# A change to a kernel

A Trainium2 kernel in raw Bass. Each change is traced through the code before it is run; then its result is given, and at the end why.

## The inputs

From the reference program:

~~~python
D_MODEL = 1024
BATCH = 1
SEQ = 512
DEPTH = 1
DEC_BATCH = 8
DEC_SEQ = 4
PAST_LEN = 2048
PAGE_SIZE = 128
D_MIX = D_MODEL
NSA_WIDTH = D_MIX // 2
GM_WIDTH = D_MIX - NSA_WIDTH
HEAD_DIM = 64
N_HEADS = NSA_WIDTH // HEAD_DIM
N_KV = 2
HPG = N_HEADS // N_KV
KV_WIDTH = N_KV * HEAD_DIM
L_BLK = 64
N_SEL = 16
WINDOW = 512
WIN_QBLK = 128
SEL_QBLK = 16
CMP_HIDDEN = 2 * HEAD_DIM
GM_DIM = 64
GM_GROUPS = GM_WIDTH // GM_DIM
CHUNK = 128
N_EGROUPS = 4
EXPERTS_PER_GROUP = 4
N_EXPERTS = N_EGROUPS * EXPERTS_PER_GROUP
TOP_K = 2
EXPERT_HIDDEN = 512
N_PROJ = NSA_WIDTH + 6 * KV_WIDTH + 3 * N_HEADS + 2 * GM_WIDTH
EPS = 1e-6
NEG_INF = -1e30
kernel_name = 'hymba_gmlp_nsa_hmoe_step'
~~~

The reference program's inputs, by name, type and shape:

~~~text
x_prompt: float32 [1, 512, 1024]
x_sample: float32 [8, 4, 1024]
cache_cmp_kv: float32 [1, 160, 128, 2, 2, 64]
cache_sel_kv: float32 [1, 160, 128, 2, 2, 64]
state_win_kv: float32 [1, 8, 512, 2, 2, 64]
page_table: int32 [8, 16]
norm1_g: float32 [1, 1024]
w_in: float32 [1, 1024, 2328]
pe_cmp: float32 [1, 2, 64, 64]
w_cmp1: float32 [1, 2, 4096, 128]
w_cmp2: float32 [1, 2, 128, 64]
gm_ln_g: float32 [1, 8, 64]
gm_ln_b: float32 [1, 8, 64]
w_spatial: float32 [1, 8, 128, 128]
b_spatial: float32 [1, 8, 128]
out_norm_g: float32 [1, 1024]
w_out: float32 [1, 1024, 1024]
norm2_g: float32 [1, 1024]
w_router_group: float32 [1, 1024, 4]
b_router_group: float32 [1, 4]
w_router_expert: float32 [1, 1024, 16]
b_router_expert: float32 [1, 16]
w_gate_e: float32 [1, 16, 1024, 512]
w_up_e: float32 [1, 16, 1024, 512]
w_down_e: float32 [1, 16, 512, 1024]
final_norm_g: float32 [1024]
~~~

## The kernel

This version passes the check below. Parts that the changes do not touch are left out, as marked.

~~~python
from contextlib import ExitStack
import numpy as np
import concourse.bass as bass
from concourse import mybir
F32 = mybir.dt.float32
I32 = mybir.dt.int32
U32 = mybir.dt.uint32
ALU = mybir.AluOpType
ACT = mybir.ActivationFunctionType
AX = mybir.AxisListType.X
P = 128
D = 1024
KD = D // P
SEQ = 512
NB, NT = 8, 4
NS = NB * NT
TOK = SEQ + NS
PT = SEQ // P
TILES = PT + 1
ROWS = [P] * PT + [NS]
# ... lines 21 to 28 left out
W = 512
# ... lines 30 to 63 left out
C_ID, C_ONE, C_TRI, C_IE = 0, 128, 256, 384
# ... lines 65 to 136 left out
def hybrid_layer(nc, t, o):
    scratch_h2 = nc.dram_tensor("h2_rows", (TOK, D), F32, kind="Internal").ap()
    scratch_x3 = nc.dram_tensor("x3_rows", (TOK + CAP, D), F32, kind="Internal").ap()
    with ExitStack() as ctx:
# ... lines 141 to 143 left out
        def sem(name):
            if name not in sems:
                sems[name] = ctx.enter_context(nc.semaphore(name))
            return sems[name]
# ... lines 148 to 152 left out
        kvn = sb("kvn", [P, TILES, W])
        ugr = sb("ugr", [P, TILES * W])
        vnr = sb("vnr", [P, TILES * W])
        tabs = sb("tabs", [P, 4096])
# ... lines 157 to 162 left out
        vcp = sb("vcp", [P, W])
# ... lines 164 to 166 left out
        vec = sb("vec", [P, 3 * KD])
        pages = sb("pages", [1, P], I32)
        small = sb("small", [P, 160])
# ... lines 170 to 184 left out
        pb = [ps[:, i, :] for i in range(8)]
        ident = cst[:, C_ID:C_ID + P]
# ... lines 187 to 202 left out
        lng = tabs[:, 0:512]
        lnb = tabs[:, 512:1024]
        wst = tabs[:, 1024:2048].rearrange("p (g n) -> p g n", g=GM)
        lsq = tabs[:, 2048:2560]
        wss = tabs[0:NS, 2560:2816].rearrange("p (g n) -> p g n", g=GM)
        bst = tabs[:, 2816:2824]
        bss = tabs[0:NS, 2824:2832]
        lst = tabs[:, 2832:2872]
# ... lines 211 to 218 left out
        prob = [tabs[:, 1024 * k:1024 * (k + 1)].rearrange("p (g n) -> p g n", g=G) for k in range(3)]
        pts = [xr[:, 3072 + 1024 * k:4096 + 1024 * k].rearrange("p (g n) -> p g n", g=G) for k in range(2)]
        xc = rt[:, 224:352]
        distance = tabs[:, 3072:3584]
        oT = [tabs[:, 3584:4096], xr[:, 2048:2560]]
        pair_scaled = xr[:, 2560:3072]
# ... lines 225 to 231 stand in the diff
        br = work[:, 2208:2228]
        wrg = work[:, 2240:2496].rearrange("p (c n) -> p c n", c=KD)
        brg = work[:, 2496:2520]
        quarter_sum = work[:, 2520:2544]
# ... lines 236 to 238 left out
        xe = [ugr[:, 1024 * k:1024 * (k + 1)] for k in range(2)]
        xeT = [vnr[:, 1024 * k:1024 * (k + 1)].rearrange("p (c n) -> p c n", c=KD) for k in range(2)]
# ... lines 241 to 257 left out
        up_slots = (ring[:, 5, :], ring[:, 3, :], tabs[:, :])
# ... lines 259 to 284 left out
        gf = [buf[:, PT * W:TILES * W] for buf in (ugr, vnr)]
        pt_quarters = x2[:, PT, 0:256]
        gf_quarters = x2[:, PT, 256:512]
        same_row = x2[:, PT, 512:512 + P]
        four_units = x2[:, PT, 768:768 + NS]
        SQUARED = (0, 1, PT, 2, 3)
        y_last = tabs[:, 1024:2048]
        token_row = work[:, 0:TOK]
        rows_of_last = cst[:, C_SL:C_SL + TOK]
        down_slots = ([ring[:, 0, D * f:D * f + D] for f in range(FE)], [ring[:, 1, D * f:D * f + D] for f in range(FE)],
                      [work[:, D:2 * D], work[:, 2 * D:3 * D], xr[:, SLOT:SLOT + D], cst[:, C_HS:C_HS + D]])
# ... lines 296 to 307 left out
        def after(eng, name, value):
            if not isinstance(value, int) or value > 0:
                eng.wait_ge(sem(name), value)
# ... lines 311 to 365 left out
        ORDER = (0, 1, 2, PT, 3)
        block = ctx.enter_context(nc.Block())
        @block.sync
        def _(sp):
            def load(dst, src, name):
                sp.dma_start(dst, src).then_inc(sem(name), 16)
# ... lines 372 to 376 left out
            load(vec[:, 0:KD], t["g1"], "g1_in")
# ... lines 378 to 384 left out
            load(vec[:, KD:2 * KD], t["gout"], "pe_in")
            load(pe[:, :, :], t["pe"], "pe_in")
            load(w2[:, :, :], t["w2"], "pe_in")
            load(g2w, t["g2"].to_broadcast([32, D]), "pe_in")
# ... lines 389 to 392 left out
            load(lng, t["ln_g"].to_broadcast([P, 512]), "gm_in")
            load(lnb, t["ln_b"].to_broadcast([P, 512]), "gm_in")
            load(tabs[:, 1024:2048], t["ws_t"], "gm_in")
            load(tabs[0:NS, 2560:2816], t["ws_s"], "gm_in")
# ... lines 397 to 427 left out
            def x_rows(i, name):
                load(x2[0:ROWS[i], i, :], t["x"][i * P:i * P + ROWS[i], :], name)
# ... lines 430 to 443 left out
            w_out(0)
            sp.wait_ge(sem("samp_pv"), 2)
            w_out(1)
            sp.wait_ge(sem("attn_done"), 1)
            for i in range(2, TILES):
# ... lines 449 to 455 stand in the diff
                    return t[name][e]
                return t[name][bass.ds(e, 1), :, :].rearrange("o p n -> (o p) n")
            def gate(e, n, par, turn):
                after(sp, "g_mm", n)
                load(ring[:, WG[par], :], slab("w_gate", e), "wg_in%d" % par)
            def gate_in_turn(e, n):
                after(sp, "g_mm", n - 2)
                load(gate_slots[n % 3], slab("w_gate", e), "wg_in%d" % (n % 3))
            def up(e, n, par, turn):
                after(sp, "u_mm", n)
                load(ring[:, WU[par], :], slab("w_up", e), "wu_in%d" % par)
            def up_in_turn(e, n):
# ... lines 468 to 474 left out
                after(sp, "u_mm", {2: 0, 3: 0, 4: 1}.get(n, n - 2))
# ... lines 476 to 483 left out
            def down(e, n, par, turn):
                after(sp, "y_mm", 2 * n)
# ... lines 486 to 488 left out
            for n in range(FIXED):
                load(ring[:, n, :], slab("w_down", n), "wd_in%d" % n)
            sp.wait_ge(sem("osamp_mm"), 1)
            up_in_turn(1, 1)
# ... lines 493 to 499 stand in the diff
            def expert_of(n):
                return sp.value_load(expert_at[0:1, n - FIXED:n - FIXED + 1], min_val=0, max_val=E - 1)
            placed = {FIXED: expert_of(FIXED)}
            sp.wait_ge(sem("xe_in0"), 16)
            gate_in_turn(placed[2], 2)
            sp.wait_ge(sem("logit_mm"), 2 * TILES - 1)
            for k in range(2):
                sp.wait_ge(sem("h2_out%d" % k), 16 * (3 - k))
# ... lines 508 to 512 left out
            def down_in_turn(n):
                after(sp, "y_mm", 2 * n - 4)
                if n == E - 1:
                    for f in range(FE):
                        load(down_slots[n % 3][f], slab("w_down", placed[n])[:, D * f:D * f + D], "wd_last%d" % f)
# ... lines 518 to 521 left out
                for f in range(FE - 1 if n == FIXED else 0, FE):
                    if n == FIXED:
                        sp.wait_ge(sem("u_mm"), 2)
                    load(down_slots[2][f], slab("w_down", placed[n])[:, D * f:D * f + D], "wd_in2")
            for n in range(FIXED + 1, E):
                if n == E - 1:
                    down_in_turn(n - 1)
                if n == FIXED + 2:
# ... lines 530 to 532 left out
                    for f in range(FE - 1):
                        load(down_slots[2][f], slab("w_down", placed[FIXED])[:, D * f:D * f + D], "wd_in2")
# ... lines 535 to 548 left out
            for i in (2, 0, 1, 3):
                load(x2[:, i, :], scratch_x3[i * P:i * P + P, :], "x3_in%d" % i)
            sp.wait_ge(sem("y_mm"), 2 * E - 2)
            load(pt_quarters, scratch_x3[SEQ:TOK, :].rearrange("p (q n) -> q p n", q=4), "vectors_in")
            load(gf_quarters, t["gf"].rearrange("o (q n) -> q o n", q=4).to_broadcast([4, NS, 256]), "vectors_in")
            for i in NORM_ORDER[0:TILES - 2]:
                sp.wait_ge(sem("out_ready"), NORMED[i] + 1)
                sp.dma_start(o[0][i * P:(i + 1) * P, :], x2[:, i, :]).then_inc(sem("stored"), 16)
            i = NORM_ORDER[TILES - 1]
            for n in range(2):
                sp.wait_ge(sem("out_ready"), TILES + n)
                sp.dma_start(o[0][i * P:(i + 1) * P, W * n:W * n + W], x2[:, i, W * n:W * n + W]).then_inc(sem("stored"), 16)
            sp.wait_ge(sem("stored"), 16 * (TILES + 4))
        @block.tensor
        def _(te):
            def mm(out, lhsT, rhs, start=True, stop=True):
                return nc.tensor.matmul(out, lhsT, rhs, start=start, stop=stop)
            def position_bias():
# ... lines 567 to 569 left out
                for k in range(KD):
                    nc.tensor.transpose(pb[7][:, 128 + 32 * k:160 + 32 * k], g2w[:, P * k:P * k + P], ident[0:32, 0:32])
# ... lines 572 to 631 left out
            def turned(n):
                nb, i = divmod(n, TILES)
                rows = ROWS[i]
# ... lines 635 to 639 left out
                for m in range(turn[nb]):
# ... lines 641 to 646 left out
                    ins = nc.tensor.transpose(bank[:, 128 * m:128 * m + rows], src, ident[0:rows, 0:rows])
                ins.then_inc(sem("turned"), 1)
            def small_scores(hf):
# ... lines 650 to 653 left out
                after(te, "samp_o", hf)
# ... lines 655 to 668 left out
            def importance(hf):
# ... lines 670 to 672 left out
                nc.tensor.transpose(pb[STREAM][0:32, 0:128], small[:, 96:128], ident).then_inc(sem("imp_mm"), 1)
            def window_turned(hf):
# ... lines 675 to 679 left out
                nc.tensor.transpose(pb[SMALL][0:32, 0:128], pwin[:, WIN:WINW], ident).then_inc(sem("win_turned"), 1)
# ... lines 681 to 691 left out
            def selected_turned(hf, m):
# ... lines 693 to 698 left out
                if m == 3:
                    nc.tensor.transpose(pb[SMALL][0:32, 0:128], psel[:, PAST:SELW], ident).then_inc(sem("sel_turned"), 1)
# ... lines 701 to 748 left out
            def compressed_turned(c):
                te.wait_ge(sem("pcp_ready"), c + 1)
                nc.tensor.transpose(pb[7][:, 128:256], xc, ident).then_inc(sem("pct_mm"), 1)
# ... lines 752 to 872 left out
            def mix_turn(r):
# ... lines 874 to 884 left out
                ins.then_inc(sem("mix_used"), 1)
            wo = ring[:, 4:6, :].rearrange("p s n -> p (s n)").rearrange("p (k n) -> p k n", k=KD)
            def out_product(r, n):
# ... lines 888 to 894 left out
                if i == PT:
                    for k in range(KD):
                        for q in range(4):
                            ins = mm(pb[5][NS * q:NS * q + NS, 0:256], mixT[r % 2][:, k, 0:NS],
                                     wo[:, k, 256 * q:256 * q + 256], k == 0, k == KD - 1)
                            if k == KD - 1 and q % 2:
                                ins.then_inc(sem("out_mm"), 1)
# ... lines 902 to 910 left out
                ins.then_inc(sem("out_mm"), 1)
# ... lines 912 to 933 left out
            def rows_in_columns(r, h):
                i = ORDER[r]
                rows = ROWS[i]
                te.wait_ge(sem("x2_ready"), 2 * r + h + 1)
                if r == 0:
                    te.wait_ge(sem("osamp_out"), 1)
# ... lines 940 to 945 left out
            def router_parts(r):
# ... lines 947 to 956 left out
                ins.then_inc(sem("logit_mm"), 1)
            def router_sum(r):
# ... lines 959 to 961 left out
                mm(pb[7][0:rows, 256:280], part_logits[r % 2][:, 0:rows], quarter_sum).then_inc(sem("logit_mm"), 1)
# ... lines 963 to 1061 left out
            def gate_up(e, n, par, turn, light_done=None, cap=CAP, in_turn=False):
                te.wait_ge(sem("xt_ready"), 2 * n + 2)
# ... lines 1064 to 1100 left out
            def light_gate_up(n):
                te.wait_ge(sem("xt_ready"), 2 * n + 2)
# ... lines 1103 to 1148 left out
            def middle_gate_up(n):
                te.wait_ge(sem("xt_ready"), 2 * n + 2)
# ... lines 1151 to 1193 left out
            def tiny_gate_up(n):
                te.wait_ge(sem("xt_ready"), 2 * n + 2)
# ... lines 1196 to 1212 left out
            def tiny_turned(n):
# ... lines 1214 to 1216 left out
                nc.tensor.transpose(pb[5 + 2 * (n % 2)][:, 0:P], h_tiny, ident).then_inc(sem("hl_turned"), 1)
# ... lines 1218 to 1320 left out
        def _(act):
# ... lines 1322 to 1342 left out
            def samples_projected(nb, n, bank):
# ... lines 1344 to 1348 left out
                for j in range(4):
                    r = slice(NS * j, NS * j + NS)
                    if nb >= BLK_V:
                        ins = A((vn, ug)[nb - BLK_V][0:NS, PT, P * j:P * j + P], bank[r, 0:P], ACT.Gelu_apprx_tanh,
                                scale=rtok[r, PT:TILES])
# ... lines 1354 to 1360 left out
                    else:
                        keys = min(70 * j + 70, 256) - 70 * j
                        ins = A(kvn[0:NS, PT, 256 + 70 * j:256 + 70 * j + keys], bank[r, 0:keys], ACT.Copy,
                                scale=rtok[r, PT:TILES])
# ... lines 1365 to 1367 left out
            def projected(n):
# ... lines 1369 to 1374 left out
                elif nb >= BLK_V:
                    A((vn, ug)[nb - BLK_V][0:rows, i, :], bank[0:rows, :], ACT.Gelu_apprx_tanh, scale=rtok[0:rows, i:i + 1]).then_inc(sem("proj_out"), 1)
                elif nb == BLK_Q:
                    if i >= 2:
                        act.wait_ge(sem("turned"), i - 1)
                    for g in range(G):
                        ins = A(stg[0:rows, n % 2, :].rearrange("p (h g d) -> p g h d", h=HPG, g=G)[:, g],
                                bank[0:rows, :].rearrange("p (g h d) -> p g h d", h=HPG, g=G)[:, g],
                                ACT.Copy, scale=rsq[0:rows, i:i + 1])
                    ins.then_inc(sem("proj_out"), 1)
                elif nb == BLK_KC:
                    if i == 0:
                        act.wait_ge(sem("turned"), TILES)
                    A(stk[0:rows, i % 4, :], bank[0:rows, 0:256], ACT.Copy, scale=rtok[0:rows, i:i + 1])
                    A(kvn[0:rows, i, 0:256], bank[0:rows, 256:512], ACT.Copy, scale=rtok[0:rows, i:i + 1]).then_inc(sem("proj_out"), 1)
                else:
                    A(kvn[0:rows, i, 256:512], bank[0:rows, 0:256], ACT.Copy, scale=rtok[0:rows, i:i + 1])
                    A(gates[0:rows, i, :], bank[0:rows, 256:280], ACT.Copy, scale=rtok[0:rows, i:i + 1]).then_inc(sem("proj_out"), 1)
            def importance(hf):
                act.wait_ge(sem("imp_mm"), hf + 1)
                nc.scalar.copy(ptc[hf], pb[STREAM][0:32, 0:128]).then_inc(sem("ptc_out"), 1)
            def compressed_weights(hf):
                act.wait_ge(sem("cmp_biased"), hf + 1)
                A(small[:, 96:128], small[:, 96:128], ACT.Exp, scale=-1.0, bias=small[:, 128:129],
                  accum_out=small[:, 131:132]).then_inc(sem("pc_exp"), 1)
            def window_weights(hf):
                act.wait_ge(sem("win_biased"), hf + 1)
                A(pwin, pwin, ACT.Exp, scale=-1.0, bias=small[:, 130:131],
                  accum_out=small[:, 133:134]).then_inc(sem("pw_ready"), 1)
            def window_turned(hf):
                act.wait_ge(sem("win_turned"), hf + 1)
                nc.scalar.copy(pwin[:, 0:WIN], pb[STREAM][:, :])
                nc.scalar.copy(ptcw, pb[SMALL][0:32, 0:128]).then_inc(sem("ptw_out"), 1)
            def selected_weights(hf):
                act.wait_ge(sem("sel_low"), hf + 1)
                A(psel, psel, ACT.Exp, scale=-1.0, bias=small[:, 129:130],
                  accum_out=small[:, 132:133]).then_inc(sem("ps_ready"), 1)
            def selected_turned(hf, m):
                act.wait_ge(sem("sel_turned"), 5 * hf + m + 1)
                nc.scalar.copy(psel[:, 512 * m:512 * m + 512], pb[STREAM][:, :]).then_inc(sem("pts_out"), 1)
                if m == 3:
                    act.wait_ge(sem("sel_turned"), 5 * hf + 5)
                    nc.scalar.copy(ptcs, pb[SMALL][0:32, 0:128]).then_inc(sem("pts_out"), 1)
# ... lines 1418 to 1430 left out
            def compressed_exp(c):
                act.wait_ge(sem("pcx_ready"), c + 1)
                A(xc, xc, ACT.Exp, scale=-1.0).then_inc(sem("pce_ready"), 1)
            def compressed_out(c):
                act.wait_ge(sem("pcv_mm"), c + 1)
                for k in range(2):
                    nc.scalar.copy(ov[:, 2 * c + k, :], pb[7 - k][:, :]).then_inc(sem("pcv_ready"), 1)
            def exponentials(s):
# ... lines 1439 to 1444 left out
                for h in hs:
                    for g in range(G):
# ... lines 1447 to 1449 left out
                        A(v, v, ACT.Exp, scale=-1.0, bias=rt[:, 160 + u % 32:161 + u % 32],
                          accum_out=rt[:, total:total + 1]).then_inc(sem("probs"), 1)
                        u += 1
            def probs_out(s):
# ... lines 1454 to 1458 left out
                nc.scalar.copy(pts[s % 2][:, 0, 0:n], pb[4][:, 0:n]).then_inc(sem("pt_out0"), 1)
            def results_out(pair, s):
                act.wait_ge(sem("pv_mm"), s + 1)
                after(act, "o_turned", pair - 1)
                nc.scalar.copy(oT[pair % 2], pb[6][:, :]).then_inc(sem("oT_ready"), 1)
# ... lines 1464 to 1467 left out
            nc.scalar.copy(vec[:, 2 * KD:3 * KD], pb[7][:, 128:384].rearrange("p (k n) -> p k n", k=KD)[:, :, 0])
            nc.scalar.copy(peb[:, :], pb[7][:, 500:502]).then_inc(sem("peb_ready"), 1)
# ... lines 1470 to 1478 left out
            A(gates[:, :, :], gates[:, :, :], ACT.Exp, scale=-1.0).then_inc(sem("gate_exp"), 1)
# ... lines 1480 to 1491 left out
            for n in range(2):
                ins = nc.scalar.copy(kvn[32 + 32 * n:64 + 32 * n, PT, :], pb[7][32 * n:32 * n + 32, :])
# ... lines 1494 to 1506 left out
            def gated_square(i):
                after(act, "mix_sq", i)
                A(vcp[0:ROWS[i], :], ug[0:ROWS[i], i, :], ACT.Square,
                  accum_out=rt[0:ROWS[i], 362 + i:363 + i]).then_inc(sem("mix_sq"), 1)
            def mix_square(i, junk):
                act.wait_ge(sem("mix_sq"), TILES + ORDER.index(i))
                A(junk, ov[0:ROWS[i], i, :], ACT.Square, accum_out=rt[0:ROWS[i], 367 + i:368 + i]).then_inc(sem("mix_sq"), 1)
# ... lines 1514 to 1516 left out
            def mixed(r):
                rows = ROWS[ORDER[r]]
                act.wait_ge(sem("mix_used"), r + 1)
                if r >= 2:
                    act.wait_ge(sem("out_mm"), 2 * (r - 1))
                for k in range(KD):
                    A(mixT[r % 2][:, k, 0:rows], pb[k // 4][:, P * (k % 4):P * (k % 4) + rows],
                      ACT.Copy, scale=vec[:, KD + k:KD + k + 1]).then_inc(sem("mixT_ready"), 1)
            def square_of(r, n):
                i = ORDER[r]
                act.wait_ge(sem("x2_ready"), 2 * r + n + 1)
                after(act, "x2_sq", 2 * r + n)
                A(work[0:ROWS[i], 2560:3072], x2[0:ROWS[i], i, W * n:W * n + W], ACT.Square,
                  accum_out=small[0:ROWS[i], 16 + 2 * i + n:17 + 2 * i + n]).then_inc(sem("x2_sq"), 1)
            def root_of(r):
                i = ORDER[r]
                act.wait_ge(sem("recip"), 5 + r)
                A(small[:, 48 + i:49 + i], small[:, 48 + i:49 + i], ACT.Sqrt).then_inc(sem("rstd"), 1)
            def normed(r):
# ... lines 1536 to 1544 stand in the diff
                after(act, "logit_mm", 2 * r - 1)
                nc.scalar.copy(h2T[:, 0:4, 0:rows],
                               pb[2][:, :].rearrange("p (k n) -> p k n", k=4)[:, :, 0:rows]).then_inc(sem("x2T_ready"), 1)
            for v in range(LAST + 4):
                if v == 1:
# ... lines 1550 to 1571 left out
            nc.scalar.copy(ov[0:NS, PT, :], pb[3][0:NS, :]).then_inc(sem("osamp_out"), 1)
            act.wait_ge(sem("osamp_out"), 1)
# ... lines 1574 to 1583 left out
            for r in range(1, PT):
                mixed(r + 1)
                columns_out(r - 1)
                normed(r - 1)
                square_of(r, 0)
                square_of(r, 1)
# ... lines 1590 to 1595 stand in the diff
            root_of(4)
            normed(4)
            act.wait_ge(sem("weights_ready"), 1)
            A(rt[:, 284:304], rt[:, 284:304], ACT.Exp).then_inc(sem("rt_exp"), 1)
            A(rt[:, 304:309], rt[:, 304:309], ACT.Exp).then_inc(sem("rt_exp"), 1)
            def rows_out(n):
                par = n % 2
# ... lines 1603 to 1610 stand in the diff
                after(act, "h_ready", n - 1)
                cap = cap_of(n)
                if cap == TINY_CAP:
                    A(sg_tiny, pb[2][:, 0:128], ACT.Silu).then_inc(sem("silu"), 1)
                    return
                if cap == LIGHT_CAP:
                    A(sg_light, pb[2][:, 0:256], ACT.Silu).then_inc(sem("silu"), 1)
                    return
                if cap == MIDDLE_CAP:
                    A(sg_middle, pb[2][:, 0:384], ACT.Silu).then_inc(sem("silu"), 1)
                    return
                A(sg[par][:, :, 0:cap], pb[2][:, :].rearrange("p (f n) -> p f n", f=FE)[:, :, 0:cap], ACT.Silu).then_inc(sem("silu"), 1)
            def y_out(n):
                act.wait_ge(sem("y_mm"), 2 * n + 1)
                if n not in (E - 2, E - 1):
                    after(act, "y_added", 16 * adds_to(n - 1))
                cap = cap_of(n)
                par = n % 2
                if cap == TINY_CAP:
                    for d in range(2):
                        ins = A(ye[par][0:TINY_CAP, 256 * d:256 * d + 256], pb[4 + 2 * par][32 * d:32 * d + TINY_CAP, 0:256],
                                ACT.Copy, scale=slot_w_low[32 * d:32 * d + TINY_CAP, n:n + 1])
                    ins.then_inc(sem("y_out0"), 1)
                    return
                if cap == MIDDLE_CAP:
                    A(ye[par][0:64, 0:512], pb[4 + 2 * par][0:64, :], ACT.Copy, scale=slot_w[0:64, n:n + 1])
                    act.wait_ge(sem("y_mm"), 2 * n + 2)
                    for d in range(2):
                        ins = A(ye[par][64:MIDDLE_CAP, 256 * d:256 * d + 256], pb[5 + 2 * par][32 * d:32 * d + MIDDLE_CAP - 64, 0:256],
                                ACT.Copy, scale=slot_w_rest[32 * d:32 * d + MIDDLE_CAP - 64, n:n + 1])
                    ins.then_inc(sem("y_out0"), 1)
                    return
                A(y_to(n)[:, 0:512], pb[4 + 2 * par][0:cap, :], ACT.Copy, scale=slot_w[0:cap, n:n + 1]).then_inc(sem("y_out0"), 1)
# ... lines 1644 to 1658 left out
            def squares_and_roots():
                A(small[:, 159:160], cst[:, C_ONE:C_ONE + 1], ACT.Sqrt)
                def square(i):
                    if i in (2, 3):
# ... lines 1663 to 1665 left out
                        A(ring[:, 2 + i // 4, D * (i % 4):D * (i % 4) + D].rearrange("p (n w) -> p n w", n=2),
# ... lines 1667 to 1672 left out
                    else:
                        act.wait_ge(sem("x3_summed"), SUMMED[i][1])
                        A(ring[:, 2, D * i:D * i + D], x2[:, i, :], ACT.Square,
                          accum_out=small[:, 2 * i:2 * i + 1]).then_inc(sem("x3_sq"), 1)
                def root(i):
# ... lines 1678 to 1680 left out
                    A(small[:, 32 + i:33 + i], pb[SUM_BANK[0] + 1][:, 0:1] if i == PT else small[:, 2 * i:2 * i + 1], ACT.Sqrt,
                      bias=small[:, 16:17], scale=1.0 / D).then_inc(sem("rstd"), 1)
# ... lines 1683 to 1704 left out
        def _(dve):
# ... lines 1706 to 1716 left out
            for k in range(KD):
                dve.wait_ge(sem("sq_ready"), k + 1)
                V.tensor_scalar(xT[:, k, :], xT[:, k, :], vec[:, k:k + 1], None, ALU.mult).then_inc(sem("xg_ready"), 1)
# ... lines 1720 to 1723 left out
            link(V.tensor_scalar(rtok, pb[6][:, 0:TILES], 1.0 / D, EPS, ALU.mult, ALU.add))
# ... lines 1725 to 1739 left out
            def turned(t):
                nb, i = divmod(t + BLK_Q * TILES, TILES)
                rows = ROWS[i]
                dve.wait_ge(sem("turned"), t + 1)
                bank = pb[4 + t % 2]
                if nb == BLK_Q:
                    ins = V.tensor_tensor(qT[:, :, i * P:i * P + rows],
                                          bank[:, :].rearrange("p (h n) -> p h n", h=HPG)[:, :, 0:rows],
                                          cst[:, C_QF:C_QF + HPG][:, :, None].to_broadcast([P, HPG, rows]), ALU.mult)
# ... lines 1749 to 1760 left out
                if t == TILES - 1:
                    dve.wait_ge(sem("turn_out"), TILES)
                    for g in range(G):
                        ins = V.tensor_tensor(
                            qbd[64 * g:64 * g + 64, :, 16 * g:16 * g + 16].rearrange("p b (h n) -> p b h n", h=HPG),
                            qT[64 * g:64 * g + 64, :, SEQ:TOK].rearrange("p h (b n) -> p b h n", b=NB),
                            cst[64 * g:64 * g + 64, C_QI:C_QI + HPG][:, None, :, None].to_broadcast([64, NB, HPG, NT]), ALU.mult)
# ... lines 1768 to 1930 left out
            def compressed_biased(c):
                dve.wait_ge(sem("pcs_mm"), c + 1)
                link(V.tensor_tensor(xc.rearrange("p (k h n) -> p k h n", k=2, h=H),
                                     pb[7][:, 0:128].rearrange("p (k h n) -> p k h n", k=2, h=H),
                                     cst[:, C_SL:C_SL + H][:, None, :, None].to_broadcast([P, 2, H, PBLK]), ALU.mult))
                link(V.tensor_tensor(xc, xc, cst[:, C_PB + 128 * c:C_PB + 128 * c + 128], ALU.add))
                link(V.tensor_reduce(mx, x3, AX, ALU.min))
                V.tensor_tensor(x3, x3, mx[:, :, None].to_broadcast([P, 2 * H, PBLK]), ALU.subtract
                                ).then_inc(sem("pcx_ready"), 1)
            def compressed_probs(c):
# ... lines 1941 to 1946 left out
                V.tensor_tensor(x3, x3, sm[:, :, None].to_broadcast([P, 2 * H, PBLK]), ALU.mult
# ... lines 1948 to 1951 left out
            def combine(pair):
# ... lines 1953 to 1962 left out
                link(V.tensor_tensor(scaled.rearrange("p (g h d) -> p g h d", g=G, h=HPG),
                                     pb[7][:, :].rearrange("p (h g d) -> p g h d", g=G, h=HPG),
                                     ri.rearrange("p (g h) -> p g h", g=G)[:, :, :, None].to_broadcast([P, G, HPG, HD]),
# ... lines 1966 to 1969 left out
            V.tensor_copy(hrep.rearrange("p (g h n) -> p g h n", g=G, h=HPG),
                          hp[:, 1, :].rearrange("p (g n) -> p g n", g=G)[:, :, None, :].to_broadcast([P, G, HPG, PBLK])
# ... lines 1972 to 1980 left out
            V.tensor_tensor(vcp[:, :].rearrange("p (h d) -> p h d", h=H),
                            small[:, 96:160][:, None, :].to_broadcast([P, H, HD]),
                            cst[:, C_VM:C_VM + H][:, :, None].to_broadcast([P, H, HD]), ALU.mult
# ... lines 1984 to 1997 left out
            def mix_mean(part):
                link(V.tensor_scalar(part, part, 1.0 / W, EPS, ALU.mult, ALU.add))
                V.reciprocal(part, part).then_inc(sem("recip"), 1)
            def mix_scaled(i):
                rows = ROWS[i]
# ... lines 2003 to 2040 left out
            wk = rt[:, 314:324].rearrange("p (i k) -> p i k", k=2)
            prod = rt[:, 324:356].rearrange("p (k e) -> p k e", k=2)
            pos = rt[:, 440:450].rearrange("p (i k) -> p i k", k=2)
            gsum = rt[:, 450:455]
# ... lines 2045 to 2051 stand in the diff
                for a, b, n in ((0, 0, 4), (4, 8, E)):
                    V.tensor_tensor(wrg[:, :, b:b + n], wr[:, :, a:a + n],
                                    vec[:, 2 * KD:3 * KD][:, :, None].to_broadcast([P, KD, n]), ALU.mult)
                    ins = V.tensor_copy(brg[:, b:b + n], br[:, a:a + n])
                link(ins)
# ... lines 2057 to 2059 left out
                dve.wait_ge(sem("iota"), 2)
# ... lines 2061 to 2064 left out
            def residual(r, n):
                i = ORDER[r]
# ... lines 2067 to 2070 left out
                dve.wait_ge(sem("out_mm"), 2 * r + n + 1)
                if i == PT:
                    for q in (2 * n, 2 * n + 1):
                        v = x2[0:NS, PT, 256 * q:256 * q + 256]
                        ins = V.tensor_tensor(v, pb[5][NS * q:NS * q + NS, 0:256], v, ALU.add)
                else:
                    v = x2[:, i, W * n:W * n + W]
                    ins = V.tensor_tensor(v, pb[4 + n][:, :], v, ALU.add)
                ins.then_inc(sem("x2_ready"), 1)
            def norm_of(r):
                i = ORDER[r]
# ... lines 2082 to 2084 left out
                link(V.tensor_scalar(rs, rs, 1.0 / D, EPS, ALU.mult, ALU.add))
                V.reciprocal(rs, rs).then_inc(sem("recip"), 1)
            def columns_out(r):
                rows = ROWS[ORDER[r]]
                dve.wait_ge(sem("x2_turned"), 2 * r + 2)
                after(dve, "logit_mm", 2 * r - 1)
                V.tensor_copy(h2T[:, 4:8, 0:rows],
                              pb[3][:, :].rearrange("p (k n) -> p k n", k=4)[:, :, 0:rows]).then_inc(sem("x2T_ready"), 1)
            def parts_out(r):
                rows = ROWS[ORDER[r]]
                dve.wait_ge(sem("logit_mm"), 2 * r + 1)
                V.tensor_copy(part_logits[r % 2][:, 0:rows], pb[7][:, 0:rows]).then_inc(sem("part_out"), 1)
            def chosen_of(r):
                i = ORDER[r]
                rows = ROWS[i]
                lg = logits[:, 24 * r:24 * r + 24]
                dve.wait_ge(sem("rstd"), 5 + r)
                dve.wait_ge(sem("logit_mm"), 2 * r + 2)
# ... lines 2103 to 2108 left out
                link(V.tensor_tensor(le.rearrange("p (g e) -> p g e", g=4), lg[:, 8:24].rearrange("p (g e) -> p g e", g=4),
                                     mask4[:, :, None].to_broadcast([P, 4, 4]), ALU.add))
# ... lines 2111 to 2125 left out
            def placed(r):
                dve.wait_ge(sem("pos_mm"), r + 1)
                link(V.tensor_tensor(prod, chosen[:, r, :, :],
                                     pb[6][:, None, E * r:E * r + E].to_broadcast([P, 2, E]), ALU.mult))
# ... lines 2130 to 2135 left out
            def slots_of(r):
                rows = ROWS[ORDER[r]]
                V.tensor_tensor(in_slot[0:rows, r, :, 0:CAP], slot_row[0:rows, None, :].to_broadcast([rows, 2, CAP]),
                                pos[0:rows, r, :, None].to_broadcast([rows, 2, CAP]), ALU.is_equal
# ... lines 2140 to 2177 left out
            def tokens_from(found, dst, step):
                cap, cols = found.shape
# ... lines 2180 to 2194 left out
            def experts_weighed():
# ... lines 2196 to 2198 left out
                link(V.tensor_tensor(heavier, count_key[:, None, :].to_broadcast([P, n, n]),
                                     count_key[:, :, None].to_broadcast([P, n, n]), ALU.is_gt))
                link(V.tensor_reduce(rank, heavier, AX, ALU.add))
            def experts_ranked():
                n = E - FIXED
                link(V.tensor_tensor(placing, rank[:, None, :].to_broadcast([P, n, n]),
                                     cst[:, C_SX:C_SX + n][:, :, None].to_broadcast([P, n, n]), ALU.is_equal))
                link(V.tensor_tensor(picked, placing,
                                     cst[:, C_IE + FIXED:C_IE + E][:, None, :].to_broadcast([P, n, n]), ALU.mult))
                link(V.tensor_reduce(in_place, picked, AX, ALU.add))
                V.tensor_copy(expert_at, in_place).then_inc(sem("experts_placed"), 1)
            def in_order(table):
                n = E - FIXED
                link(V.tensor_tensor(picked, placing, table[:, None, FIXED:E].to_broadcast([P, n, n]), ALU.mult))
# ... lines 2213 to 2251 left out
            V.tensor_tensor(slot_of[:, :, :, 1, :], chosen, wk[:, :, :, None].to_broadcast([P, TILES, 2, E]), ALU.mult
                            ).then_inc(sem("weights_ready"), 1)
            def rows_out(n):
                par = n % 2
# ... lines 2256 to 2263 stand in the diff
                dve.wait_ge(sem("silu"), n + 1)
                cap = cap_of(n)
                if cap < CAP:
                    after(dve, "hl_turned", split_before(n if same_kind(n) else n - 1))
                    if cap == TINY_CAP:
                        ins = V.tensor_tensor(h_tiny, sg_tiny, pb[3][:, 0:128], ALU.mult)
                    elif cap == LIGHT_CAP:
# ... lines 2271 to 2275 left out
                after(dve, "y_mm", 2 if n == 1 else 2 * n - 2)
                V.tensor_tensor(he[par][:, :, 0:cap], sg[par][:, :, 0:cap], pb[3][:, :].rearrange("p (f n) -> p f n", f=FE)[:, :, 0:cap], ALU.mult
# ... lines 2278 to 2288 left out
            def y_out(n):
                dve.wait_ge(sem("y_mm"), 2 * n + 2)
                if n not in (E - 2, E - 1):
                    after(dve, "y_added", 16 * adds_to(n - 1))
                cap = cap_of(n)
                par = n % 2
                if cap == TINY_CAP:
# ... lines 2296 to 2300 left out
                if cap == MIDDLE_CAP:
# ... lines 2302 to 2308 left out
                if cap == LIGHT_CAP:
# ... lines 2310 to 2312 left out
                V.tensor_scalar(y_to(n)[:, 512:1024], pb[5 + 2 * par][0:cap, :], slot_w[0:cap, n:n + 1], None, ALU.mult
                                ).then_inc(sem("y_out1"), 1)
            def last_expert_rows():
                dve.wait_ge(sem("iota"), 3)
# ... lines 2317 to 2342 left out
                if b == 0:
                    split_columns(E - 1)
            experts(0)
            more = dve.value_load(ints[0:1, 80:81], min_val=0, max_val=1)
            y_out(E - 1)
# ... lines 2348 to 2354 stand in the diff
                bank = pb[SUM_BANK[i] + n]
                if i == PT:
                    ins = V.tensor_tensor(pt_quarters, bank[:, 0:256], pt_quarters, ALU.add)
                else:
                    v = x2[:, i, W * n:W * n + W]
                    ins = V.tensor_tensor(bank if i == 2 else v, bank, v, ALU.add)
                ins.then_inc(sem("x3_summed"), 1)
            def last_norm(i):
# ... lines 2363 to 2365 left out
                if i in (2, 3):
                    for n in range(2):
                        ins = V.scalar_tensor_tensor(out=x2[:, i, W * n:W * n + W], in0=pb[SUM_BANK[i] + n], scalar=rs,
# ... lines 2369 to 2373 left out
                                           op0=ALU.mult, op1=ALU.mult).then_inc(sem("out_ready"), 1)
                else:
                    for n in range(2):
                        v = x2[:, i, W * n:W * n + W]
                        ins = V.scalar_tensor_tensor(out=v, in0=v, scalar=rs, in1=gf[n],
# ... lines 2379 to 2385 stand in the diff
                link(V.tensor_copy(same_row.rearrange("p (q m) -> p q m", q=4), four_units[:, None, :].to_broadcast([P, 4, NS])))
                summed(0, 0)
                summed(0, 1)
                summed(1, 0)
                summed(1, 1)
# ... lines 2391 to 2401 left out
            with dve.Else():
                V.tensor_tensor(over_shift, chosen, caps[:, None, None, :].to_broadcast([P, TILES, 2, E]), ALU.mult
# ... lines 2404 to 2424 left out
        def _(po):
            def store(dst, src, name, n=16):
                po.dma_start(dst, src).then_inc(sem(name), 16)
            nc.gpsimd.iota(ints[:, 20:25], pattern=[[P, TILES]], base=0, channel_multiplier=1).then_inc(sem("iota"), 1)
            cmp_dst = ring[:, 2:4, :].rearrange("p s n -> p (s n)")
            def half_pages(s):
                numbers = page_numbers(po, 32 * s + PAGES)
                after(po, "cmp_mm", 2 * s)
# ... lines 2433 to 2440 left out
            for i in range(TILES):
                po.wait_ge(sem("proj_out"), BLK_KC * TILES + i + 1)
                dst = o[2][i * P:i * P + P] if i < PT else o[3]
                po.dma_start(dst, stk[0:ROWS[i], i % 4, :]).then_inc(sem("kvc_first" if i == 0 else "kvc_out"), 16)
            half_pages(2)
            for i in range(TILES):
                rows = ROWS[i]
# ... lines 2448 to 2465 left out
            nc.gpsimd.tensor_tensor(psel[:, 0:PAST].rearrange("p (b l) -> p b l", b=BLKS),
                                    penalty[:, :, None].to_broadcast([P, BLKS, L]),
                                    cst[:, C_OF:C_OF + L][:, None, :].to_broadcast([P, BLKS, L]), ALU.add
                                    ).then_inc(sem("penalty_spread"), 1)
            po.wait_ge(sem("attn_done"), 1)
            nc.gpsimd.iota(slot_row_i, pattern=[[1, CAP]], base=1, channel_multiplier=0).then_inc(sem("iota"), 1)
            nc.gpsimd.iota(token_row_i, pattern=[[1, TOK]], base=0, channel_multiplier=0).then_inc(sem("iota"), 1)
            def raw_rows_stored(r):
                i = ORDER[r]
# ... lines 2475 to 2506 stand in the diff
                po.wait_ge(sem("h2_out%d" % k), 16 * (3 - k))
            po.wait_ge(sem("slots_ready"), 1)
            last_token = po.to_reg(TOK - 1)
            def gathered(n):
                after(po, "xt_mm", n - 1)
                if n == FIXED:
                    po.wait_ge(sem("slots_ready"), 2)
                cap = cap_of(n)
                po.indirect_dma_start(xe[n % 2][0:cap, :], None, scratch_h2,
                                      bass.IndirectOffsetOnAxis(slot_tokens[0:cap, n:n + 1].bitcast(U32), 0),
                                      bounds_check=last_token, oob_is_err=False).then_inc(sem("xe_in%d" % (n % 2)), 16)
            def added(n):
# ... lines 2519 to 2522 left out
                after(po, "y_added", 16 * adds_to(n))
                cap = cap_of(n)
                po.indirect_dma_start(scratch_x3, bass.IndirectOffsetOnAxis(slot_tokens[0:cap, n:n + 1].bitcast(U32), 0),
                                      ye[n % 2][0:cap, :], None, compute_op=ALU.add, bounds_check=last_token, oob_is_err=False).then_inc(sem("y_added"), 16)
# ... lines 2527 to 2553 left out
def _layouts(inp):
    def a(name):
        return np.asarray(inp[name])
    x = np.concatenate([a("x_prompt")[0], a("x_sample").reshape(NS, D)], 0)
# ... lines 2558 to 2563 left out
    return {
# ... lines 2565 to 2583 left out
        "g2": a("norm2_g")[0].reshape(1, D), "gf": a("final_norm_g").reshape(1, D),
        "w_gate": a("w_gate_e")[0].reshape(E, KD, P, EH).transpose(0, 2, 1, 3).reshape(E, P, SLOT),
        "w_up": a("w_up_e")[0].reshape(E, KD, P, EH).transpose(0, 2, 1, 3).reshape(E, P, SLOT),
        "w_down": a("w_down_e")[0].reshape(E, FE, P, D).transpose(0, 2, 1, 3).reshape(E, P, SLOT),
    }
_OUTS = [(SEQ, D), (NS, D)] + [(SEQ, 256), (NS, 256)] * 3 + [(NS, 512)]
_SHAPES = [(1, SEQ, D), (NB, NT, D)] + [(1, 1, SEQ, 2, G, HD), (1, NB, NT, 2, G, HD)] * 3 + [(1, NB, NT, GM, HD)]
# ... lines 2591 to 2605 left out
~~~

## The check

Each version is built for the chip and then run in the instruction-level simulator with its race detector on. The run must end, and the outputs must be finite and agree with the reference within bounds. A version can fail by a data race, a semaphore race, a deadlock, NaN or inf, wrong values, a read of memory that it has not written, or a refusal by the build. The simulator fills memory that was never written with NaN and refuses most reads of bytes that still belong to an earlier tile.

## Change 1, to the kernel above

~~~diff
--- before.py
+++ after.py
@@ -225,7 +225,7 @@
         pcT = [rt[:, 0:128], oT[0][:, 0:128]]
         mixT = [work[:, 1024 * k:1024 * (k + 1)].rearrange("p (c n) -> p c n", c=KD) for k in range(2)]
         x2 = xr[:, :].rearrange("p (i n) -> p i n", i=TILES)
-        g2 = tabs[:, 0:1024]
+        g2c = vec[:, 2 * KD:3 * KD]
         h2 = [tabs[:, 1024 * (1 + k):1024 * (2 + k)] for k in range(2)]
         h2T = tabs[:, 3072:4096].rearrange("p (c n) -> p c n", c=KD)
         wr = work[:, 2048:2208].rearrange("p (c n) -> p c n", c=KD)
@@ -449,7 +449,6 @@
                 x_rows(i, "x_in1")
             load(wr, t["w_router"], "vectors_in")
             load(br, t["b_router"].to_broadcast([P, 20]), "vectors_in")
-            load(g2, t["g2"].to_broadcast([P, D]), "vectors_in")
             NEAR = 5
             def slab(name, e):
                 if isinstance(e, int):
@@ -493,7 +492,7 @@
             sp.wait_ge(sem("mix_used"), ORDER.index(PT) + 1)
             for n in range(2):
                 load(gf[n], t["gf"][:, W * n:W * n + W].to_broadcast([P, W]), "vectors_in")
-            sp.wait_ge(sem("out_mm"), 2 * TILES)
+            sp.wait_ge(sem("logit_mm"), 2 * PT)
             gate_in_turn(1, 1)
             sp.wait_ge(sem("x2_out"), 16 * (TILES + 1))
             sp.wait_ge(sem("experts_placed"), 1)
@@ -1536,9 +1535,13 @@
                 i = ORDER[r]
                 rows = ROWS[i]
                 act.wait_ge(sem("rstd"), 5 + r)
-                act.wait_ge(sem("h2_ready"), 2 * r + 1)
-                A(h2[r % 2][0:rows, :], h2[r % 2][0:rows, :], ACT.Copy, scale=small[0:rows, 48 + i:49 + i]
+                after(act, "h2_out%d" % (r % 2), 16 * (r // 2))
+                A(h2[r % 2][0:rows, :], x2[0:rows, i, :], ACT.Copy, scale=small[0:rows, 48 + i:49 + i]
                   ).then_inc(sem("h2_ready"), 1)
+            def rows_cleared():
+                act.wait_ge(sem("mix_used"), TILES)
+                for n in range(2):
+                    A(xe[n].rearrange("p (c n) -> p c n", c=KD), ident[:, None, :].to_broadcast([P, KD, P]), ACT.Copy, scale=0.0).then_inc(sem("osamp_out"), 1)
             def columns_out(r):
                 rows = ROWS[ORDER[r]]
                 act.wait_ge(sem("x2_turned"), 2 * r + 1)
@@ -1590,6 +1593,7 @@
                 root_of(r)
             columns_out(3)
             normed(3)
+            rows_cleared()
             square_of(4, 0)
             columns_out(4)
             square_of(4, 1)
@@ -1603,8 +1607,9 @@
                 act.wait_ge(sem("xt_mm"), n + 1)
                 after(act, "u_mm", n - 1)
                 cap = cap_of(n)
-                nc.scalar.copy(xeT[par][:, 0:4, 0:cap], pb[0][:, :].rearrange("p (k n) -> p k n", k=4)[:, :, 0:cap]
-                               ).then_inc(sem("xt_ready"), 1)
+                for c in range(4):
+                    ins = A(xeT[par][:, c, 0:cap], pb[0][:, P * c:P * c + cap], ACT.Copy, scale=g2c[:, c:c + 1])
+                ins.then_inc(sem("xt_ready"), 1)
             def silu(n):
                 par = n % 2
                 act.wait_ge(sem("g_mm"), n + 1)
@@ -2045,7 +2050,7 @@
             second16 = rt[:, 456:472]
             nowhere = work[0:CAP, 2544:2544 + E]
             def routing_prepared():
-                dve.wait_ge(sem("vectors_in"), 48)
+                dve.wait_ge(sem("vectors_in"), 32)
                 link(V.memset(work[:, 2240:2520], 0.0))
                 V.tensor_reduce(quarter_sum, ident.rearrange("p (q c) -> p c q", q=4)[:, 0:24, :], AX, ALU.add)
                 link(V.memset(brg[:, 4:8], -BIG))
@@ -2256,8 +2261,8 @@
                 dve.wait_ge(sem("xt_mm"), n + 1)
                 after(dve, "u_mm", n - 1)
                 cap = cap_of(n)
-                V.tensor_copy(xeT[par][:, 4:8, 0:cap], pb[1][:, :].rearrange("p (k n) -> p k n", k=4)[:, :, 0:cap]
-                              ).then_inc(sem("xt_ready"), 1)
+                V.tensor_tensor(xeT[par][:, 4:8, 0:cap], pb[1][:, :].rearrange("p (k n) -> p k n", k=4)[:, :, 0:cap],
+                                g2c[:, 4:8][:, :, None].to_broadcast([P, 4, cap]), ALU.mult).then_inc(sem("xt_ready"), 1)
             def multiplied(n):
                 par = n % 2
                 dve.wait_ge(sem("u_mm"), n + 1)
@@ -2348,7 +2353,7 @@
             def summed(i, n):
                 j = SUMMED[i][n]
                 if i == PT:
-                    dve.wait_ge(sem("vectors_in"), 16 * (5 + 2))
+                    dve.wait_ge(sem("vectors_in"), 16 * (4 + 2))
                 elif n == 0:
                     dve.wait_ge(sem("x3_in%d" % i), 16)
                 dve.wait_ge(sem("spread_mm"), j)
@@ -2379,7 +2384,7 @@
                                                      op0=ALU.mult, op1=ALU.mult)
                     ins.then_inc(sem("out_ready"), 1)
             def sums_and_norms():
-                dve.wait_ge(sem("vectors_in"), 80)
+                dve.wait_ge(sem("vectors_in"), 64)
                 link(V.memset(small[:, 0:16], 1.0))
                 link(V.memset(small[:, 16:17], EPS))
                 link(V.tensor_reduce(four_units, ident.rearrange("p (q m) -> p m q", q=4), AX, ALU.add))
@@ -2475,32 +2480,17 @@
                 rows = ROWS[i]
                 po.wait_ge(sem("x2_ready"), 2 * r + 2)
                 po.dma_start(scratch_x3[i * P:i * P + rows, :], x2[0:rows, i, :]).then_inc(sem("x2_out"), 16)
-            def times_vector(r):
-                i = ORDER[r]
-                rows = ROWS[i]
-                after(po, "h2_out%d" % (r % 2), 16 * (r // 2))
-                for n in range(2):
-                    po.wait_ge(sem("x2_ready"), 2 * r + n + 1)
-                    ins = nc.gpsimd.tensor_tensor(h2[r % 2][0:rows, W * n:W * n + W], x2[0:rows, i, W * n:W * n + W],
-                                                  g2[0:rows, W * n:W * n + W], ALU.mult)
-                ins.then_inc(sem("h2_ready"), 1)
             def rows_stored(r):
                 i = ORDER[r]
                 rows = ROWS[i]
-                po.wait_ge(sem("h2_ready"), 2 * r + 2)
+                po.wait_ge(sem("h2_ready"), r + 1)
                 po.dma_start(scratch_h2[i * P:i * P + rows, :], h2[r % 2][0:rows, :]
                              ).then_inc(sem("h2_out%d" % (r % 2)), 16)
-            po.wait_ge(sem("vectors_in"), 48)
             for r in range(PT):
-                times_vector(r)
                 raw_rows_stored(r)
                 rows_stored(r)
-            po.wait_ge(sem("mix_used"), TILES)
-            for k in range(2):
-                nc.gpsimd.memset(xe[k], 0.0).then_inc(sem("iota"), 1)
-            po.wait_ge(sem("iota"), 5)
+            po.wait_ge(sem("osamp_out"), 3)
             po.dma_start(scratch_x3[TOK:TOK + CAP, :], xe[0][0:CAP, :]).then_inc(sem("x2_out"), 16)
-            times_vector(PT)
             rows_stored(PT)
             raw_rows_stored(PT)
             for k in range(2):
~~~

### Trace

1. Hunks in order.
- (a) `g2` (tabs 0:1024) becomes `g2c = vec[:, 2*KD:3*KD]`, which is [P, 8].
- (b) The `g2` load on `vectors_in` goes.
- (c) Before `gate_in_turn(1, 1)`, sp waits `logit_mm` 8 in place of `out_mm` 10.
- (d) `normed` reads x2, writes h2, waits `h2_out`, and increments `h2_ready` once per r. `rows_cleared` is new: ACT zeroes xe and increments `osamp_out` twice. It is called after `normed(3)`.
- (e) ACT `rows_out` becomes four scaled activations from pb[0].
- (f) `routing_prepared` waits 32.
- (g) DVE `rows_out` multiplies pb[1] by g2c.
- (h) `summed` waits 96 and `sums_and_norms` waits 64.
- (i) The Pool engine loses `times_vector`, the `vectors_in` wait and the memsets. `rows_stored` waits r+1, and the pad-row store waits `osamp_out` 3.

2. Is the gain the right vector, and written before use? PE transposes `g2w[:, P*k:P*k+P]` to `pb[7][:, 128+32*k:...]`. ACT copies column 0 of each of the 8 blocks to `vec[:, 2*KD:3*KD]`. So g2c[p, k] = g2[128k+p]. `w_gate` is laid out by `reshape(E, KD, P, EH).transpose(0, 2, 1, 3)`, the same d = 128c+p, so xeT chunk c needs column c. ACT uses c 0..3 and DVE uses 4:8. `routing_prepared` already reads the same columns for wrg. The other printed vec writes are columns 0:8 and 8:16. The copy is followed on ACT by the one with `peb_ready`, long before expert 0.

3. Does moving the gain keep the value? Before: h2 = x2·g2·rstd. Now the stored row is x2·rstd, and g2 is applied after the gather and transpose. A product per column commutes with both. The router scales its weights by vec and transposes x2 under `x2_ready`, so it does not need g2 in h2. No printed line other than `gathered` reads `scratch_h2`. Empty slots hold zeros or old finite rows, and a finite gain keeps them finite.

4. Semaphore counts on `vectors_in`. Loads are wr, br (32), gf[0], gf[1] (64), pt_quarters, gf_quarters (96). The waits are 32, 64 and 96, so each equals its prefix.
Could gf's early increments satisfy the 32 wait before br lands? gf issues after `mix_used` 4, while `routing_prepared` sits at an unprinted point of the DVE program. The pair of wait and later loads has the same edges as before, one load fewer on the early side; no edge that kept gf behind the DVE wait was removed in the printed lines. The Pool wait is gone, so there is one less wait on `vectors_in`. The 64 wait against pt_quarters (issued after `y_mm` 2E-2) is likewise unchanged in edges. The call position cannot be read, so a little risk stays.

5. `normed` by hand. ACT order: normed(0), (1), (2) in the loop at r=1, 2, 3, then normed(3), then normed(4).
- r=0: `h2_out0` ≥ 0 is skipped; `rstd` 5; writes h2[0]; `h2_ready` = 1.
- r=2: `h2_out0` ≥ 16, met only by the store of r=0, since store 2 needs `h2_ready` 3.
- r=3: `h2_out1` ≥ 16, store 1.
- r=4: `h2_out0` ≥ 32, store 2.
The Pool engine runs raw(0), stored(0) with `h2_ready` 1, and so on to raw(3) (`x2_ready` 8), stored(3) (`h2_ready` 4). At normed(2) ACT needs stored(0), which needs only normed(0) and `x2_ready` 2. At normed(4) it needs stored(2), which needs raw(2) and normed(2). No cycle forms.

6. Are x2 and the h2 bytes free for ACT? `rstd` 5+r follows the root, which follows the reciprocal of both squares; `square_of` itself waited `x2_ready` 2r+1 and 2r+2, so both halves of x2 are written. The small column comes from `root_of`, with `rstd` waited. h2 occupies tabs 1024:3072, the old prob[1] and prob[2]. Their PE readers precede the out products, and PE matmuls complete in order, so `x2_ready`, hence `rstd`, lies behind them.
Later overwrites of x2: `down_slots[2]` contains `xr[:, SLOT:SLOT + D]`; with KD·EH = 4096 that is x2 row PT, read by normed(3). sp waits `h2_out1` ≥ 32 beforehand, and store 3 follows normed(3). `tabs[:, :]` as an up slot needs stores finished; `h2_out0` ≥ 48 and `h2_out1` ≥ 32 give that where the printed order puts it.

7. `rows_cleared`. xe[0] and xe[1] are ugr 0:2048; gf[0] is ugr 2048:2560, disjoint. ug rows are read by the mix transposes, and `mix_used` ≥ 5 covers all five; mixed(4) on ACT already required it. Shapes: xe[n] as [P, 8, 128], source ident with a step-0 middle dim, scale 0.0, so 0·{0, 1} = 0. All 128 partitions and 1024 columns are covered.
`osamp_out`: 1 from the ov copy, then 2 and 3, all by ACT. Waits are 1 (PE and ACT) and 3 (Pool). Every increment is from one FIFO engine, so 3 means both clears are complete. The Pool engine waits 3 after stored(3), and `rows_cleared` follows normed(3), so this is met.
After that come stored(4), needing `h2_ready` 5, and raw(4). normed(4) needs `h2_out0` 32, already issued. No hang. `gathered` writes xe later on Pool, after that same wait.

8. `iota` loses increments 4 and 5. Printed waits are 2 and 3, met by the three iota instructions; the wait for 5 was removed. No printed wait asks `h2_ready` for more than 5.

9. Hunk (c): does `logit_mm` 8 cover what `out_mm` 10 covered? `logit_mm` 8 is router_sum(3); `gate_slots` and the PE loop are left out. If slot 1 shares ring 4:6 with `wo`, the matmuls of out_product(4) that read the shared part must precede router_sum(3) on PE. ACT shows mixed(4) in the loop at r=3, ahead of columns_out(2) and columns_out(3), and router_parts(3) needs columns_out(3), with the sum after DVE `parts_out`. A PE stream in step with that issues out_product(4) early; ACT's square_of(4, 0), needing out_mm 9, comes right after normed(3). The order is likely but not printed.
Hang? router_sum(3) needs no later sp load that is printed: wr, br and x come before it. sp proceeds.

10. `rows_out` operands. ACT reads pb[0] chunks [P, cap], scale [P, 1] in SBUF, writing xeT chunks; the last of four increments `xt_ready`, and ACT is strict FIFO (the Trainium skill's TensorE page states that queue). DVE reads a single PSUM input (pb[1]) and an SBUF broadcast, which the Trainium skill's PSUM page allows: at most one tensor input from PSUM. ACT and DVE stay on different banks. `xt_ready` still grows by 2 per expert. Covered columns 0:cap are unchanged, so no unwritten column is newly read.

11. Weighing. No certain failure appears. The riskiest new access is ACT's write of h2[r%2] against the earlier store, closed by `after(act, "h2_out%d" % (r % 2), 16 * (r // 2))`. The residual doubt is the replaced wait ahead of `gate_in_turn(1, 1)`, which would show as a data race on `wo`, and less so the shared `vectors_in` counts. The forecast is a pass.

Verdict before the run: it passes the check (chance of passing: 85 in 100).

### Result

The version passed the check. It also gave the right result on a Trainium2 chip.

## Why change 1 passed

A near version deadlocked:

~~~text
DeadlockException: Deadlock detected!
simulate(): machine quiescent with 7 timeline(s) still parked — deadlock:
  The program has branches, so an instruction said to be still to come may never run.
  Core 0: DVE is stuck at I-10053 (EventSemaphore, just before kernel.py:2362): vectors_in (Sem120) is 96 and must be >= 112. Everything found on this core that adds to it has run; SP I-2544 (DMACopy, kernel.py:371) is the last in program order.
[cut]
~~~

From that version to this one:

~~~diff
--- before.py
+++ after.py
@@ -2354,5 +2354,5 @@
                 j = SUMMED[i][n]
                 if i == PT:
-                    dve.wait_ge(sem("vectors_in"), 16 * (5 + 2))
+                    dve.wait_ge(sem("vectors_in"), 16 * (4 + 2))
                 elif n == 0:
                     dve.wait_ge(sem("x3_in%d" % i), 16)
~~~

Removing `load(g2, t["g2"].to_broadcast([P, D]), "vectors_in")` takes 16 from a counter that every later wait on `vectors_in` counts from zero. The loads left are wr, br, gf[0], gf[1], `pt_quarters` and `gf_quarters`: six, so the final value is 96.

The waits have to come down with it. The change lowers 48 to 32 in `routing_prepared`, 80 to 64 in `sums_and_norms`, and 16 * (5 + 2) = 112 to 16 * (4 + 2) = 96 in `summed`; the Pool engine's wait for 48 goes with `times_vector`.

The near version differs in the `summed` line alone. Its message says DVE is stuck with `vectors_in` at 96 where it "must be >= 112", and that everything found that adds to it has run. That is the missing seventh load. The kernel before the change had seven loads, which met 112.

The rule, that a wait must not exceed the increments that can reach it, comes from the code and the message; a DMA adds 16 by its `then_inc(sem(name), 16)`.

The value itself survives because g2 is applied per column after the gather, by `scale=g2c[:, c:c + 1]` and the DVE product with `g2c[:, 4:8]`. The passing run and the chip run bear that out.

The trace in hindsight. The forecast was right. Step 4 decided it: it counts 32, 64, 96 and matches each wait to its prefix, the very count the near version missed. Step 11 nevertheless names the h2 write as the riskiest access.

One small false step. Step 9 says that square_of(4, 0) "comes right after normed(3)", but the change puts `rows_cleared()` between the two; the order that step 9 uses is not affected. Step 3's "No printed line other than `gathered` reads `scratch_h2`" holds for the printed lines. Step 4 stands too: the Pool wait that went is not an edge between the DVE wait and the gf loads.

Step 9 rested on left-out lines (`gate_slots`, the PE loop), as did step 4 on where `routing_prepared` is called; the pass shows no race or hang there in the simulator.

To carry over. When a change drops a load from a semaphore shared by several loads, recount the total and every later wait on that semaphore, including waits written as products such as `16 * (5 + 2)`.
